# A change to a kernel

A Trainium2 kernel in raw Bass. Each change is traced through the code before it is run; then its result is given, and at the end why.

## The inputs

From the reference program:

~~~python
D_MODEL = 1024
BATCH = 1
SEQ = 1024
DEPTH = 1
HEAD_DIM = 64
ATTN_HEADS_PER_GROUP = 8
DILATED_GROUPS = ((128, 1), (512, 4), (2048, 16))
N_GROUPS = 3
ATTN_WIDTH = ATTN_HEADS_PER_GROUP * HEAD_DIM
N_ATTN_HEADS = N_GROUPS * ATTN_HEADS_PER_GROUP
QBLOCK = 128
N_BUCKETS = 32
MAX_DISTANCE = 2048
RWKV_HEADS = 8
RWKV_HEAD_SIZE = 64
RWKV_WIDTH = RWKV_HEADS * RWKV_HEAD_SIZE
DECAY_LORA = 64
AAA_LORA = 64
GN_EPS = 64e-5
RMS_EPS = 1e-6
QKV_COLS = 3 * N_GROUPS * ATTN_WIDTH
OFF_ATTN_GATE = QKV_COLS
OFF_RWKV = OFF_ATTN_GATE + ATTN_WIDTH
RWKV_SHIFT_COLS = 3 * RWKV_WIDTH + DECAY_LORA + AAA_LORA
OFF_RWKV_GATE = OFF_RWKV + RWKV_SHIFT_COLS
OFF_MERGE = OFF_RWKV_GATE + RWKV_WIDTH
IN_COLS = OFF_MERGE + 2 * D_MODEL
GRID_W = 64
CTX_LEN = 256
MLA_HEADS = 8
QK_NOPE = 64
QK_ROPE = 32
QK_DIM = QK_NOPE + QK_ROPE
V_DIM = 64
Q_LORA = 384
KV_LORA = 256
ROPE_THETA = 10000.0
Q_BLOCK = 128
F_GROUPS = 4
F_GROUP_DIM = 128
D_F = F_GROUPS * F_GROUP_DIM
OFF_Q = 0
def setup_inputs(seed=0):
    out = dict(first_inputs(seed))
    for name, value in second_inputs(seed + 1).items():
        if name != "x":
            out[name + "_2"] = value
    return out
def setup_inputs(seed=0):
    import zlib
    import numpy as np
    out = dict(_drawn_inputs(seed))
    spreads = {}
    factors = {'rwkv_w_up': 3.317,
     'rwkv_ln_b': 7.772,
     'ctx_2': 8.0,
     'c_ctx_2': 8.0,
     'b_mod_2': 6.295,
     'norm1_g_2': 8.0,
     'q_a_norm_g_2': 8.0,
     'kv_a_norm_g_2': 8.0,
     'w_q_up_2': 6.768,
     'q_norm_g_2': 8.0,
     'k_norm_g_2': 8.0,
     'norm2_g_2': 8.0}
    for name, (base, spread) in spreads.items():
        noise = np.random.default_rng([zlib.crc32(name.encode()), seed]).standard_normal(out[name].shape)
        drawn = base * np.exp(spread * noise) if base else spread * noise
        out[name] = __import__('jax').numpy.asarray(drawn.astype(out[name].dtype))
    for name, factor in factors.items():
        out[name] = (out[name] * factor).astype(out[name].dtype)
    return out
~~~

## The kernel

This version passes the check below. Parts that the changes do not touch are left out, as marked.

~~~python
import math
from contextlib import ExitStack
import numpy as np
import concourse.bass as bass
from concourse import mybir
F32 = mybir.dt.float32
F32R = mybir.dt.float32r
BF16 = mybir.dt.bfloat16
U32 = mybir.dt.uint32
ALU = mybir.AluOpType
ACT = mybir.ActivationFunctionType
X = mybir.AxisListType.X
# ... lines 13 to 90 left out
def build(nc, A, out):
# ... lines 92 to 135 left out
    with ctx:
# ... lines 137 to 450 left out
        def rwkv(hp):
# ... lines 452 to 476 left out
                      + [OFF_Z + m * P for m in range(4)] + [OFF_MERGE + m * P for m in range(16)])
            PIECES = len(starts)
            FIRST = 2 * RW
            def piece_load(sp, i):
                if i >= 2:
                    sp.wait_ge(S("st_hi"), i - 1)
                    sp.wait_ge(S("st_lo"), i - 1)
                sp.dma_start(raw[:, i % 2], wcols(w_in, starts[i], starts[i] + P)).then_inc(S(f"st_raw{i % 2}"), 16)
            def piece_high(act, i):
                if i >= PIECES:
                    return
                act.wait_ge(S(f"st_raw{i % 2}"), 16 * (i // 2 + 1))
                if i >= 3:
                    act.wait_ge(S("st_mm"), 2 * (i - 3) + 2)
                high(act, whi[:, i % 3], raw[:, i % 2]).then_inc(S("st_hi"), 1)
            def piece_low(dve, i):
                if i >= PIECES:
                    return
                dve.wait_ge(S("st_hi"), i + 1)
                low(dve, wlo[:, i % 3], raw[:, i % 2], whi[:, i % 3]).then_inc(S("st_lo"), 1)
            def blocks_in(sp, c):
                sp.wait_ge(S("rw_ldump"), 64 * (c + 1))
                for half in range(2):
                    for blk in range(4):
                        o = half * 64 + blk * SUB
                        sp.dma_start(lt[half * 64 + 16 * c:half * 64 + 16 * c + 16, blk, :, :],
                                     l_d[16 * c:16 * c + 16, o:o + SUB, o:o + SUB]).then_inc(S("rw_lin"), 16)
            unit = [0]
            def piece_products(pe, count, banks):
                for _i in range(count):
                    n, k = divmod(unit[0], KD)
                    unit[0] += 1
                    i, x = divmod(n, 2)
                    if k == 0:
                        if x == 0:
                            pe.wait_ge(S("st_hi"), i + 1)
                            pe.wait_ge(S("st_lo"), i + 1)
                        if n >= len(banks):
                            pe.wait_ge(S("st_ev"), n - len(banks) + 1)
                    mm = products(pe, ps[:, banks[n % len(banks)], :], (whi[:, i % 3, k, :], wlo[:, i % 3, k, :]),
                                  tuple(h[:, k, x * 512:(x + 1) * 512] for h in hp), k == 0, k == KD - 1)
                    if k == KD - 1:
                        mm.then_inc(S("st_mm"), 1)
            def gate_store(act, n):
                act.wait_ge(S("st_ev"), n + 1)
                act.dma_start(gates_d[:, n // 2 - RW, n % 2 * 512:(n % 2 + 1) * 512], zo[:, n % 2, :]
                              ).then_inc(S(f"st_out{n % 2}"), 16)
            def gate_evac(act, n, banks, split=True):
                act.wait_ge(S("st_mm"), n + 1)
                if n >= FIRST + 2:
                    act.wait_ge(S(f"st_out{n % 2}"), 16 * ((n - FIRST) // 2))
                act.activation(zo[:, n % 2, :], ps[:, banks[n % len(banks)], :],
                               ACT.Silu if n // 2 < RW + 8 else ACT.Sigmoid).then_inc(S("st_ev"), 1)
                if n not in (FIRST, 2 * EDGE[0], 2 * EDGE[1]):
                    gate_store(act, n - 1)
                if n % 2 and split:
                    piece_high(act, n // 2 + 3)
            line_stack = ExitStack()
            tab = sb(line_stack, "rel_tab", [33, 24])
            hot = sb(line_stack, "hot", [33, 3, 384])
            line = sb(line_stack, "line", [HEADS, 3, 384])
            def constants_in(sp):
                with nc.allow_non_contiguous_dma("per-channel vectors"):
                    for dst, src in ((ident[:, :], A["c_ident"]), (tab[0:32, :], A["rel_bias"]), (hot[:, :, :], A["c_hot"]),
                                     (gains[:, 0, :], vec(A["pre_norm_gain"][0]))):
                        sp.dma_start(dst, src).then_inc(S("c_in"), 16)
            def lines_out(sp):
                sp.wait_ge(S("at_line"), 1)
                sp.dma_start(line_d.rearrange("g h y -> h g y"), line[:, :, :]).then_inc(S("at_line_out"), 16)
            def lines_on_pe(pe):
                pe.wait_ge(S("c_in"), 64)
                pe.wait_ge(S("at_tab"), 1)
                for g in range(3):
                    mm = pe.matmul(ps[0:HEADS, g, 0:384], tab[:, g * HEADS:(g + 1) * HEADS], hot[:, g, :],
                                   start=True, stop=True)
                mm.then_inc(S("at_line_mm"), 1)
                pe.wait_ge(S("at_line"), 1)
            def lines_on_dve(dve):
                dve.memset(tab[32:33, :], MASKED).then_inc(S("at_tab"), 1)
                dve.wait_ge(S("c_in"), 64)
# ... lines 557 to 573 stand in the diff
                   head={"sp": {0: constants_in, 4: lines_out}, "pe": lines_on_pe, "dve": lines_on_dve})
            line_stack.close()
            wide = ExitStack()
            kv = sb(wide, "kv", [P, 8, T + 1])
            rl = sb(wide, "rl", [P, 5, T + 1])
            def place_of(c):
                return rl[:, c, :] if c < 4 else rl[:, 4, :] if c == 12 else kv[:, c - 4, :]
            MODS = 12
            with ExitStack() as st:
                diff = wraw[:, 2, :]
                cv = sb(st, "cv", [P, KD, 2])
                cz = sb(st, "cz", [P, KD, 32])
                bm = sb(st, "bm", [P, 6, KD])
                mw = sb(st, "mod_w", [P, 2, KD, 512])
                mr = wraw[:, 3, 0:512]
                sel = sb(st, "mod_sel", [P, 2])
                banks = (0, 1, 2, 3, 4, 5)
                block = st.enter_context(nc.Block())
                @block.sync
                def _(sp):
                    with nc.allow_non_contiguous_dma("per-channel vectors"):
                        sp.dma_start(cv[:, :, 0], vec(A["c_2"][0])).then_inc(S("mod_in"), 16)
                        sp.dma_start(cv[:, :, 1], vec(A["c_ctx_2"][0])).then_inc(S("mod_in"), 16)
                        sp.dma_start(bm[:, :, :], A["b_mod_2"][0].rearrange("(s k p) -> p s k", p=P, s=6)
                                     ).then_inc(S("mod_in"), 16)
                    for i in range(3, EDGE[0] + 4):
                        piece_load(sp, i)
                @block.gpsimd
                def _(gp):
                    for s_ in range(MODS):
                        if s_ >= 2:
                            gp.wait_ge(S("mod_mm"), s_ - 1)
                        gp.dma_start(mw[:, s_ % 2], wcols(A["w_mod_2"][0], 512 * s_, 512 * s_ + 512)
                                     ).then_inc(S(f"mod_w{s_ % 2}"), 16)
                    for g in range(3):
                        gp.dma_start(lines_d[g], bass.AP(tensor=line_d.tensor, offset=g * HEADS * 384,
                                                         ap=[[384, HEADS], [0, P], [1, 384]])
                                     ).then_inc(S("at_lines"), 16)
                @block.tensor
                def _(pe):
                    def mod_rows(s_):
                        pe.wait_ge(S(f"mod_w{s_ % 2}"), 16 * (s_ // 2 + 1))
                        pe.wait_ge(S("mod_c"), 1)
                        if s_:
                            pe.wait_ge(S("mod_r"), s_)
                        for k in range(KD):
                            q = 32 * (k % 4)
                            mm = pe.matmul(ps[q:q + 32, 6, :], cz[:, k, :], mw[:, s_ % 2, k, :],
                                           start=(k < 4), stop=(k >= 4))
                        mm.then_inc(S("mod_mm"), 1)
                    def mod_columns(s_):
                        pe.wait_ge(S("mod_r"), s_ + 1)
                        if s_:
                            pe.wait_ge(S("mod_ev"), s_)
                        else:
                            pe.wait_ge(S("mod_sel"), 1)
                        for c in range(4):
                            mm = pe.matmul(ps[:, 7, 2 * c:2 * c + 2], mr[:, c * P:(c + 1) * P], sel[:, :],
                                           start=True, stop=True)
                        mm.then_inc(S("mod_col"), 1)
                    for n in range(FIRST):
                        piece_products(pe, KD, banks)
                        s_ = n // 2
                        if n % 2 and s_ < MODS:
                            mod_rows(s_)
                        if n % 2 and s_:
                            mod_columns(s_ - 1)
                    piece_products(pe, 2 * KD, banks)
                @block.scalar
                def _(act):
# ... lines 644 to 649 stand in the diff
                        high(act, place_of(order[m])[:, 1 + x * 512:513 + x * 512], ps[:, banks[n % 6], :]
                             ).then_inc(S("st_ev"), 1)
                        if x:
                            piece_high(act, m + 3)
                            if m < MODS:
                                act.wait_ge(S("mod_mm"), m + 1)
                                if m:
                                    act.wait_ge(S("mod_col"), m)
                                high(act, mr[:, :], ps[:, 6, :]).then_inc(S("mod_r"), 1)
                    gate_evac(act, FIRST, banks)
                    gate_evac(act, FIRST + 1, banks, split=False)
                    gate_store(act, FIRST + 1)
# ... lines 662 to 667 stand in the diff
                                      ).then_inc(S("mod_sel"), 1)
                    dve.memset(rl[:, :, 0:1], 0.0)
                    link(dve.memset(kv[:, :, 0:1], 0.0))
                    link(dve.tensor_scalar(vecs[:, 7, :], vecs[:, 3, :], -1.0, 1.0, ALU.mult, ALU.add))
                    for m in range(RW):
                        piece = place_of(order[m])
                        piece_low(dve, m + 3)
                        dve.wait_ge(S("st_ev"), 2 * m + 2)
                        link(dve.tensor_tensor(diff[:, :], piece[:, 0:T], piece[:, 1:T + 1], ALU.subtract))
                        link(dve.scalar_tensor_tensor(piece[:, 1:T + 1], diff[:, :], mix[:, order[m]:order[m] + 1],
                                                      piece[:, 1:T + 1], ALU.mult, ALU.add))
                        if m:
                            s_ = m - 1
                            dve.wait_ge(S("mod_col"), s_ + 1)
                            part, c = s_ // 2, 4 * (s_ % 2)
                            dve.tensor_tensor(modv[:, part, c:c + 4, :], ps[:, 7, 0:8].rearrange("p (c v) -> p c v", v=2),
                                              bm[:, part, c:c + 4].unsqueeze(2).to_broadcast([P, 4, 2]), ALU.add
                                              ).then_inc(S("mod_ev"), 1)
            with ExitStack() as st:
                def t_(n):
                    return sb(st, "rw_" + n, [P, T])
                sig, a, cs, csm, pi, kk, w1, w2 = map(t_, ["sig", "a", "cs", "csm", "pi", "kk", "w1", "w2"])
                ar0, bt = wraw[:, 2, :], wraw[:, 3, :]
                nr = sb(st, "rw_nr", [P, 2 * NT])
                half_ = sb(st, "rw_half", [P, 2 * NT])
                mask = sb(st, "rw_mask", [P, P])
                pr_, pp = sig, csm
                banks = (6, 7)
                two = lambda b: ps[:, b:b + 2, :].rearrange("p a b -> p (a b)")
                to_scan = lambda c, j: scan_d[:, :, c, j, :].rearrange("n p t -> p n t")
                by_tile = lambda ap: ap.rearrange("p (n t) -> p n t", t=P)
                block = st.enter_context(nc.Block())
                @block.sync
                def _(sp):
                    def dump(c, g):
                        sp.wait_ge(S("rw_lev"), 4 * c + 2 * g + 2)
                        for par in range(2):
                            at = (2 * c + par) * NT + 4 * g
                            sp.dma_start(l_d[at:at + 4].rearrange("n s t -> s n t"), lbuf[:, par]
                                         ).then_inc(S("rw_ldump"), 16)
                    sp.dma_start(mask[:, :], A["c_mask_ar"][:, 0:P]).then_inc(S("rw_min"), 16)
                    piece_load(sp, 18)
                    piece_load(sp, 19)
                    piece_load(sp, 20)
                    dump(0, 0)
                    dump(0, 1)
                    piece_load(sp, 21)
                    blocks_in(sp, 0)
                    piece_load(sp, 22)
                    piece_load(sp, 23)
                    dump(1, 0)
                    dump(1, 1)
                    piece_load(sp, 24)
                    blocks_in(sp, 1)
                    piece_load(sp, 25)
                    dump(2, 0)
                    dump(2, 1)
                    piece_load(sp, 26)
                    blocks_in(sp, 2)
                    piece_load(sp, 27)
                    dump(3, 0)
                    dump(3, 1)
                @block.tensor
                def _(pe):
                    def lower(c, g):
                        pe.wait_ge(S("rw_pool"), c + 1)
                        pe.wait_ge(S("rw_ar0"), c + 1)
                        if 2 * c + g:
                            pe.wait_ge(S("rw_lev"), 2 * (2 * c + g))
                        for j in range(4):
                            cut = slice((4 * g + j) * P, (4 * g + j + 1) * P)
                            for par in range(2):
                                rows = slice(64 * par, 64 * par + 64)
                                mm = pe.matmul(ps[:, 4 + par, j * P:(j + 1) * P], bt[rows, cut], ar0[rows, cut],
                                               start=True, stop=True)
                        mm.then_inc(S("rw_lmm"), 1)
                    pe.wait_ge(S("rw_tanh"), 1)
                    for c in range(4):
                        if c:
                            pe.wait_ge(S("rw_sig"), 2 * c)
                            pe.wait_ge(S("rw_tile"), c)
                        for hf in range(2):
                            cols = slice(1 + hf * 512, 513 + hf * 512)
                            pe.matmul(ps[:, hf, :], lora[0:64, c * P:(c + 1) * P], rl[0:64, 4, cols],
                                      start=True, stop=True)
                            mm = pe.matmul(ps[:, 2 + hf, :], lora[64:P, c * P:(c + 1) * P], rl[64:P, 4, cols],
                                           start=True, stop=True)
# ... lines 755 to 787 left out
                def _(act):
                    act.activation(rl[0:64, 4, 1:T + 1], rl[0:64, 4, 1:T + 1], ACT.Tanh).then_inc(S("rw_tanh"), 1)
                    piece_high(act, EDGE[0] + 2)
# ... lines 791 to 807 left out
                def _(dve):
# ... lines 809 to 819 left out
                    piece_low(dve, EDGE[0] + 2)
                    piece = EDGE[0] + 3
                    for c in range(4):
# ... lines 823 to 831 left out
                        if c:
                            piece_low(dve, piece)
# ... lines 834 to 861 left out
                        piece_low(dve, piece)
# ... lines 863 to 865 left out
                        if c % 2:
                            piece_low(dve, piece)
# ... lines 868 to 906 left out
            with ExitStack() as st:
# ... lines 908 to 945 left out
                def _(sp):
# ... lines 947 to 958 left out
                    for i in range(28, 31):
                        piece_load(sp, i)
# ... lines 961 to 966 left out
                    for i in range(31, 34):
                        piece_load(sp, i)
                    for tt in range(2, NT):
                        sp.wait_ge(S("rw_zmm"), 2 * tt - 2)
                        blocks(tt)
                        if 32 + tt < PIECES:
                            piece_load(sp, 32 + tt)
# ... lines 974 to 1142 left out
                def _(act):
# ... lines 1144 to 1148 left out
                    piece_high(act, EDGE[1] + 2)
# ... lines 1150 to 1182 left out
                def _(dve):
                    link = Link(dve, "dve_link")
                    piece = [EDGE[1] + 3]
                    def lows(upto):
                        while (piece[0] - 2) * 2 * KD <= upto:
                            piece_low(dve, piece[0])
                            piece[0] += 1
                    piece_low(dve, EDGE[1] + 2)
# ... lines 1191 to 2625 left out
~~~

## The check

Each version is built for the chip and then run in the instruction-level simulator with its race detector on. The run must end, and the outputs must be finite and agree with the reference within bounds. A version can fail by a data race, a semaphore race, a deadlock, NaN or inf, wrong values, a read of memory that it has not written, or a refusal by the build. The simulator fills memory that was never written with NaN and refuses most reads of bytes that still belong to an earlier tile.

## Change 1, to the kernel above

~~~diff
--- before.py
+++ after.py
@@ -557,17 +557,18 @@
                 dve.wait_ge(S("at_line_mm"), 1)
                 dve.tensor_copy(line[:, :, :], ps[0:HEADS, 0:3, 0:384]).then_inc(S("at_line"), 1)
             def first_loads(sp):
-                for i in range(3):
+                for i in range(2):
                     piece_load(sp, i)
                 with nc.allow_non_contiguous_dma("per-channel vectors"):
                     for dst, src in pairs:
                         sp.dma_start(dst, src).then_inc(S("rw_c"), 16)
+                piece_load(sp, 2)
                 sp.wait_ge(S("at_line_out"), 16)
             def first_highs(act):
-                for i in range(3):
+                for i in range(2):
                     piece_high(act, i)
             def first_lows(dve):
-                for i in range(3):
+                for i in range(2):
                     piece_low(dve, i)
             norm_T([(x_rows, gains[:, 0, :], None)], hp, tag="n1",
                    tail={"sp": first_loads, "act": first_highs, "dve": first_lows},
@@ -644,6 +645,7 @@
                     act.wait_ge(S("mod_in"), 48)
                     act.wait_ge(S("mod_zero"), 1)
                     act.activation(cz[:, :, 0:2], cv[:, :, :], ACT.Silu).then_inc(S("mod_c"), 1)
+                    piece_high(act, 2)
                     for n in range(FIRST):
                         m, x = divmod(n, 2)
                         act.wait_ge(S("st_mm"), n + 1)
@@ -662,6 +664,7 @@
                 @block.vector
                 def _(dve):
                     link = Link(dve, "dve_link")
+                    piece_low(dve, 2)
                     dve.wait_ge(S("rw_c"), 16 * len(pairs))
                     dve.memset(cz[:, :, :], 0.0).then_inc(S("mod_zero"), 1)
                     dve.tensor_reduce(sel[:, :], ident[:, :].rearrange("p (j v) -> p v j", v=32)[:, 0:2, :], X, ALU.add
~~~

### Trace

1. The diff, hunk by hunk.
   - `first_loads`: the loop covers pieces 0 and 1, and `piece_load(sp, 2)` moves behind the `pairs` loads. It touches `raw[:, 0]`, `st_raw0`, and waits on `st_hi` and `st_lo`.
   - `first_highs` and `first_lows`: both loops stop at piece 1. They touch `whi`, `wlo`, `st_hi`, `st_lo`.
   - Scalar queue of the next block: `piece_high(act, 2)` is added after the `cz` activation. It reads `raw[:, 0]`, writes `whi[:, 2]` and increments `st_hi`.
   - Vector queue of the next block: `piece_low(dve, 2)` is added before the `rw_c` wait and the `cz` memset. It writes `wlo[:, 2]` and increments `st_lo`.

2. Loads. For i = 2, `piece_load` waits for `st_hi` >= 1 and `st_lo` >= 1, then overwrites slot 2 % 2 = 0. Piece 0's high and low are still in the first block's tails, so both counts reach 1, and later 2. Could the moved load overtake piece 0's readers? Those two waits close it. `st_raw0` goes from 16 to 32, and its second DMA is issued only after piece 0's high consumed the first 16, so the counts of the two loads cannot mix.

3. First block's end. The last sp line is `sp.wait_ge(S("at_line_out"), 16)`. Its producer is `lines_out`, placed in the sp head, which depends on `at_line`, not on piece 2. The DMA for piece 2 may still be in flight when the block ends. Its reader waits for `st_raw0` >= 16 * (2 // 2 + 1) = 32, so the crossing is guarded by the full completion count.

4. Next block, sp. Piece 3 waits for `st_hi` >= 2 and `st_lo` >= 2, already met by pieces 0 and 1, and fills `raw[:, 1]`. Piece 4 waits for `st_hi` >= 3 and `st_lo` >= 3, so it needs piece 2's conversion. The counts agree with the passing order: piece i raises each to i + 1.

5. Scalar queue at block start, in order:
   - `act.wait_ge(S("mod_in"), 48)`: three sp DMAs of 16 each, issued before the piece loads, so it is met.
   - `act.wait_ge(S("mod_zero"), 1)`.
   - the `cz` activation, which increments `mod_c`.
   - `piece_high(act, 2)`: waits for `st_raw0` >= 32; i = 2 is below 3, so there is no `st_mm` wait; then `st_hi` goes from 2 to 3.

6. Vector queue at block start, in order:
   - `piece_low(dve, 2)`: `dve.wait_ge(S("st_hi"), i + 1)`, that is 3.
   - `dve.wait_ge(S("rw_c"), 16 * len(pairs))`.
   - `dve.memset(cz[:, :, :], 0.0).then_inc(S("mod_zero"), 1)`.

7. Can `st_hi` be 3 when the vector queue arrives? The first block gives `st_hi` = 2, since `first_highs` now runs `range(2)`. The third increment belongs to `piece_high(act, 2)`. On the scalar queue that sits behind the wait for `mod_zero` >= 1. `mod_zero` is incremented by the memset, which on the vector queue sits behind the wait for `st_hi` >= 3. The ring is: vector wait for `st_hi` 3, scalar high of piece 2, scalar wait for `mod_zero` 1, vector memset, vector wait for `st_hi` 3. Each queue runs its own stream in order, and a wait holds what follows it.

8. Does another printed line break the ring? The `st_hi` increments printed all come from `piece_high`, and its other call in this block, `piece_high(act, m + 3)`, stands later on the same scalar queue. `mod_zero` has one printed increment, the memset. Neither the sp nor the gpsimd stream increments either one. Nothing breaks it.

9. Tensor queue meanwhile. Products n = 0 and 1 read piece 0 and need counts of 1, which hold. Banks 0 and 1 need no `st_ev`, as n < 6. After n = 1, `mod_rows(0)` waits for `mod_c` >= 1, which the blocked activation would give, so the tensor queue stops there. sp stops at piece 4. gpsimd issues `mw` slices 0 and 1, then stops at `mod_mm` >= 1. These are followers of the ring.

10. Slots otherwise. `whi[:, 2]` and `wlo[:, 2]` are first used by piece 2, and the tensor reader at n = 4 waits for both counts of 3. No unwritten read opens up, and no second accessor of `raw[:, 0]` runs ahead, because piece 4's load waits for both readers. No new operand shape appears; the calls are the same helpers on the same tiles.

11. Weighing. The moved load and the slot reuse are ordered. The two added conversions are placed on opposite sides of the `mod_zero` handshake, and the ring in step 7 closes on every schedule, independent of timing. Neither race nor bad value is found before it. The forecast is that the scalar and vector queues stop at the start of the second block and the run never ends.

Verdict before the run: it deadlocks (chance of passing: 2 in 100).

### Result

The version deadlocked.

~~~text
DeadlockException: Deadlock detected!
simulate(): machine quiescent with 47 timeline(s) still parked — deadlock:
  core 0 I-1406: parked on SemWait { wait: SyncWait { sync_type: semaphore, id: 138, ant_name: Some("mod_zero"), wait_mode: sem_ge_imm, wait_value: Some(1), wait_reg: None }, receive_overhead_ns: 8 }
  core 0 I-1546: parked on SemWait { wait: SyncWait { sync_type: semaphore, id: 113, ant_name: Some("st_hi"), wait_mode: sem_ge_imm, wait_value: Some(3), wait_reg: None }, receive_overhead_ns: 7 }
  core 0 I-407: parked on SemWait { wait: SyncWait { sync_type: semaphore, id: 113, ant_name: Some("st_hi"), wait_mode: sem_ge_imm, wait_value: Some(3), wait_reg: None }, receive_overhead_ns: 0 }
[cut]
~~~

## Trying a fix

Step 7 found this ring: the message shows `mod_zero` awaiting 1 and, twice, `st_hi` awaiting 3, matching `piece_low(dve, 2)` and step 4's load of piece 4; the rest is cut. The repair must let the `cz` memset precede the vector wait, keeping piece 2 deferred.

~~~diff
--- before.py
+++ after.py
@@ -665,7 +665,7 @@
                 def _(dve):
                     link = Link(dve, "dve_link")
-                    piece_low(dve, 2)
                     dve.wait_ge(S("rw_c"), 16 * len(pairs))
                     dve.memset(cz[:, :, :], 0.0).then_inc(S("mod_zero"), 1)
+                    piece_low(dve, 2)
                     dve.tensor_reduce(sel[:, :], ident[:, :].rearrange("p (j v) -> p v j", v=32)[:, 0:2, :], X, ALU.add
                                       ).then_inc(S("mod_sel"), 1)
~~~

The memset now waits only for `rw_c`, so `mod_zero` reaches 1, the scalar queue raises `st_hi` to 3, and the vector queue converts piece 2 before piece 3. No count or tile changes. The remaining risk is a clash in left-out lines, such as the bodies of `high` and `low` or an alias of `raw`, with piece 2's load now crossing the block end; that seems small. Chance of passing: 92 in 100.

The patched version passed the check.

The pass confirms that with the memset ahead of `piece_low(dve, 2)` the ring is gone; the patched version was not run on a chip. The patch cures the fault and keeps piece 2 deferred. It leaves the reduce into `sel` and the later vector work behind piece 2's conversion. By the code, `piece_high(act, 2)` could instead stand ahead of the scalar wait for `mod_in`, so the try was too strict in saying that the repair must let the memset precede the vector wait; no try ran that.

## Why change 1 failed

A wait holds everything behind it on its queue, so an increment that another queue needs before it can raise the awaited count has to stand ahead of it. Before the change the first block's tails converted all three pieces, and `st_hi` could reach 3 without `mod_zero`.

The rule is read from the code, with the Trainium skill's big-picture page on the architecture: each engine has its own instruction stream, and streams meet through semaphores. An unsatisfiable set of waits is what the skill's page on debugging hangs names as a cause, so a chip would hang as well (not run).

The trace in hindsight. The forecast was right, and step 7 decided it. Step 8 tested for another way out, and its claim holds: `gate_evac(act, FIRST, banks)` has an even index and the next call passes `split=False`, so neither reaches `piece_high`. The result settles that no left-out line raises `st_hi` or `mod_zero` in time. The patched version's pass bears out steps 2, 3 and 10 for the check: the moved load and the slot reuse hid no second fault.

To carry over. When either half of a produce-and-consume pair is moved, list for each engine the waits and increments that stand before the moved call, and check that the consumer's wait does not stand ahead of an increment that the producer's queue needs first, directly or through other queues.
